# A change to a kernel

A Trainium2 kernel in raw Bass. Each change is traced through the code before it is run; then its result is given, and at the end why.

## The inputs

From the reference program:

~~~python
D_MODEL = 1024
BATCH = 1
SEQ = 2048
DEPTH = 1
CHUNK = 64
Q_BLOCK = 128
MIX_WIDTH = D_MODEL
DIFF_WIDTH = MIX_WIDTH // 2
HGRN_WIDTH = MIX_WIDTH - DIFF_WIDTH
DIFF_HEAD_DIM = 64
DIFF_HEADS = DIFF_WIDTH // (2 * DIFF_HEAD_DIM)
HGRN_EXPAND = 128
HGRN_HEADS = HGRN_WIDTH // HGRN_EXPAND
HGRN_DK = HGRN_EXPAND
HGRN_DV = HGRN_WIDTH // HGRN_HEADS
D_FF = ((8 * D_MODEL + 3 * 256 - 1) // (3 * 256)) * 256
NORM_EPS = 1e-6
IN_WIDTHS = (
    2 * DIFF_HEADS * DIFF_HEAD_DIM,
    2 * DIFF_HEADS * DIFF_HEAD_DIM,
    DIFF_HEADS * 2 * DIFF_HEAD_DIM,
    HGRN_HEADS * HGRN_DK,
    HGRN_HEADS * HGRN_DK,
    HGRN_HEADS * HGRN_DV,
    HGRN_HEADS * HGRN_DV,
)
D_IN = sum(IN_WIDTHS)
SPLIT_POINTS = tuple(int(v) for v in np.cumsum(IN_WIDTHS)[:-1])
kernel_name = "hymba_diffattn_hgrn2_trunk"
_drawn_inputs = setup_inputs
def setup_inputs(seed: int = 0) -> dict:
    key = jax.random.key(seed)
    ks = jax.random.split(key, 17)
    def normal(k, shape, scale):
        return jax.random.normal(k, shape, jnp.float32) * scale
    return {
        "x": normal(ks[0], (BATCH, SEQ, D_MODEL), 1.0),
        "attn_norm_g": 1.0 + normal(ks[1], (DEPTH, D_MODEL), 0.02),
        "w_in": normal(ks[2], (DEPTH, D_MODEL, D_IN), D_MODEL ** -0.5),
        "q_norm_g": 1.0 + normal(ks[3], (DEPTH, DIFF_HEAD_DIM), 0.02),
        "k_norm_g": 1.0 + normal(ks[4], (DEPTH, DIFF_HEAD_DIM), 0.02),
        "lambda_q1": normal(ks[5], (DEPTH, DIFF_HEAD_DIM), 0.1),
        "lambda_k1": normal(ks[6], (DEPTH, DIFF_HEAD_DIM), 0.1),
        "lambda_q2": normal(ks[7], (DEPTH, DIFF_HEAD_DIM), 0.1),
        "lambda_k2": normal(ks[8], (DEPTH, DIFF_HEAD_DIM), 0.1),
        "subln_g": 1.0 + normal(ks[9], (DEPTH, 2 * DIFF_HEAD_DIM), 0.02),
        "lower_bounds": normal(ks[10], (DEPTH, HGRN_HEADS * HGRN_DK), 0.1),
        "hgrn_norm_g": 1.0 + normal(ks[11], (DEPTH, HGRN_DV), 0.02),
        "w_out": normal(ks[12], (DEPTH, MIX_WIDTH, D_MODEL), MIX_WIDTH ** -0.5),
        "ffn_norm_g": 1.0 + normal(ks[13], (DEPTH, D_MODEL), 0.02),
        "w_gate": normal(ks[14], (DEPTH, D_MODEL, D_FF), D_MODEL ** -0.5),
        "w_up": normal(ks[15], (DEPTH, D_MODEL, D_FF), D_MODEL ** -0.5),
        "w_down": normal(ks[16], (DEPTH, D_FF, D_MODEL), D_FF ** -0.5),
    }
def setup_inputs(seed=0):
    import zlib
    import numpy as np
    out = dict(_drawn_inputs(seed))
    spreads = {}
    factors = {'q_norm_g': 4.432,
     'k_norm_g': 5.52,
     'lambda_q1': 8.0,
     'lambda_k2': 2.952,
     'subln_g': 4.934,
     'hgrn_norm_g': 6.869,
     'ffn_norm_g': 4.325}
    for name, (base, spread) in spreads.items():
        noise = np.random.default_rng([zlib.crc32(name.encode()), seed]).standard_normal(out[name].shape)
        drawn = base * np.exp(spread * noise) if base else spread * noise
        out[name] = __import__('jax').numpy.asarray(drawn.astype(out[name].dtype))
    for name, factor in factors.items():
        out[name] = (out[name] * factor).astype(out[name].dtype)
    return out
~~~

## The kernel

This version passes the check below. Parts that the changes do not touch are left out, as marked.

~~~python
import math
from contextlib import ExitStack
import concourse.bass as bass
from concourse import mybir
P = 128
D = 1024
SEQ = 2048
DH = 64
HEADS = 4
W = 512
D_FF = 2816
EPS = 1e-6
LINE = 512
LAM_INIT = 0.8 - 0.6
TB = 512
# ... lines 16 to 21 stand in the diff
HALF_SLABS = KS // 2
FS = D_FF // P
OPERANDS = 7
AT_B11, AT_T2, AT_T4, AT_T3, AT_T1, AT_B21, AT_B22 = range(OPERANDS)
AT_A11, AT_S2, AT_A22, AT_S3, AT_S1, AT_A12, AT_S4, AT_A21 = range(OPERANDS + 1)
FF_A11, FF_A12, FF_S2, FF_S3, FF_A22, FF_S1, FF_S4 = range(OPERANDS)
F32 = mybir.dt.float32
# ... lines 29 to 33 left out
    def __init__(self, sem, credit=0):
        self.sem, self.credit = sem, credit
    def wait(self, eng, value):
        eng.wait_ge(self.sem, value + self.credit)
class Alloc:
    used = 0
    def __init__(self, nc, ctx, prefix):
        self.nc, self.ctx, self.prefix = nc, ctx, prefix
    def place(self, name, shape, dt):
        size = -(-math.prod(shape[1:]) * (1 if dt == mybir.dt.uint8 else 4) // 32) * 32
        Alloc.used += size
        self.ctx.callback(Alloc.free, size)
        return self.ctx.enter_context(self.nc.sbuf_tensor(f"{self.prefix}_{name}", shape, dt))
    @staticmethod
    def free(size):
        Alloc.used -= size
    def sb(self, name, shape, dt=F32):
        gap = -Alloc.used % LINE
        if gap and math.prod(shape[1:]) * 4 >= LINE:
            self.place(f"{name}_gap", [P, gap // 4], F32)
        return self.place(name, shape, dt)
    def bank(self, name):
        return self.ctx.enter_context(self.nc.psum_tensor(f"{self.prefix}_{name}", [P, 512], F32))
    def sem(self, name):
        return self.ctx.enter_context(self.nc.semaphore(f"{self.prefix}_{name}"))
def make_constants(nc, ident, pair_sel, ones, eps):
    with ExitStack() as ctx:
        a = Alloc(nc, ctx, "const")
# ... lines 62 to 65 left out
        def _(pool):
            nc.gpsimd.memset(ident[:], 0.0).then_inc(ident_zeroed, 1)
            pool.wait_ge(ident_zeroed, 1)
            nc.gpsimd.affine_select(out=ident[:], in_=ident[:], compare_op=ALU.not_equal, fill=1.0, base=0,
                                    pattern=[[-1, P]], channel_multiplier=1)
        @block.vector
        def _(dve):
            nc.vector.memset(pair_sel[:], 0.0).then_inc(pair_zeroed, 1)
            nc.vector.memset(ones[:], 1.0)
            nc.vector.memset(eps[:], EPS)
            dve.wait_ge(pair_zeroed, 1)
            for m in range(2):
                part = slice(m * DH, (m + 1) * DH)
                nc.vector.memset(pair_sel[part, m:m + 1], 1.0)
def make_level_masks(nc, pool, masks, work, made):
# ... lines 81 to 87 stand in the diff
        nc.gpsimd.memset(work[:], 1.0).then_inc(made, 1)
        view = work[:].rearrange("p (a n j) -> p a n j", a=chunks, j=j)
        for base, sign, end in ((0, 1, 0), (j - 1, -1, 1)):
            pool.wait_ge(made, steps + end + 1)
            nc.gpsimd.affine_select(out=view, in_=view, compare_op=ALU.is_ge, fill=0.0, base=base,
                                    pattern=[[0, chunks], [-sign * 2 * j, P // (2 * j)], [0, j]],
                                    channel_multiplier=sign).then_inc(made, 1)
# ... lines 95 to 100 stand in the diff
        col = (2 * pair + f) * P
        sp.dma_start(dst[:, at], view[:, k * HALF_SLABS:(k + 1) * HALF_SLABS, col:col + P]).then_inc(sem, 16)
def sum_quadrants(nc, pool, f, made, done):
    nc.gpsimd.tensor_tensor(f[:, AT_S1], f[:, AT_A21], f[:, AT_A22], ALU.add).then_inc(made, 1)
    nc.gpsimd.tensor_tensor(f[:, AT_S3], f[:, AT_A11], f[:, AT_A21], ALU.subtract).then_inc(made, 1)
    pool.wait_ge(made, done + 1)
    nc.gpsimd.tensor_tensor(f[:, AT_S2], f[:, AT_S1], f[:, AT_A11], ALU.subtract).then_inc(made, 1)
    pool.wait_ge(made, done + 3)
    nc.gpsimd.tensor_tensor(f[:, AT_S4], f[:, AT_A12], f[:, AT_S2], ALU.subtract).then_inc(made, 1)
def store_ff_sums(sp, ff, q, ahead):
    half, q = divmod(q, FS)
    for at, src in zip((FF_S1, FF_S3, FF_S2, FF_S4), (ahead.ff_sum[:, 0, :], ahead.results[:, 1, :], ahead.ff_sum[:, 1, :], ahead.ff_sum[:, 2, :])):
        dst = ff[at][:, half * (SEQ // P // 4):(half + 1) * (SEQ // P // 4), q // 2, :]
        sp.dma_start(dst, src.rearrange("p (t n) -> p t n", n=P)).then_inc(ahead.ff_sums_stored, 16)
# ... lines 115 to 125 left out
class First:
    def __init__(self, a, landed, shared, lent):
        self.k_in, self.q_in, self.rf_in, self.rqk_in, self.small_in = landed
        self.shared, self.lent = shared, lent
        queries = lent[:, 1, :].rearrange("p (w m n) -> p w m n", w=2, m=2)
        self.q_hl, self.q_lh = queries[:, 0], queries[:, 1]
        self.v = lent[:, 0, :].bitcast(F32).rearrange("p (t n) -> p t n", n=P)
        self.k = a.sb("k", [P, 2, TB], F32R)
        self.rf = a.sb("rf", [P, HEADS, TB])
        self.lams = a.sb("lams", [P, 4, DH])
        self.g_col, self.rg_col = a.sb("g_col", [P, 1]), a.sb("rg_col", [P, 1])
    def rows(self, t):
        return self.shared[:, t, :].rearrange("p (h n) -> p h n", n=TB)
class Ahead:
    PLACES = 4
    def __init__(self, a, sems, shared, lent):
# ... lines 142 to 145 left out
        self.results = a.sb("results", [P, 4, TB])
        self.ff_sum = a.sb("ff_sum", [P, 4, TB])
# ... lines 148 to 153 left out
        self.parts = (slice(0, slabs // 2 + 1), slice(slabs // 2 + 1, slabs))
# ... lines 155 to 157 left out
    def quarter(self, k):
        j, side = divmod(k // self.PLACES, 2)
        return self.w_raw[k % self.PLACES][:, j, side * 512:(side + 1) * 512]
    def load_pieces(self, sp, w_down, places):
        view = w_down.rearrange("(s j p) n -> p s j n", j=2, p=P)
        for k in range(FS // 2):
            if k % self.PLACES in places:
                sp.dma_start(self.quarter(k), view[:, k, 0, 0:512]).then_inc(self.w_in[k], 16)
# ... lines 166 to 168 left out
def head_rows(scratch, h, base, tokens):
    return scratch[h * P + base:h * P + base + P, tokens].rearrange("(m p) n -> p m n", p=DH)
def load_queries(sp, mid, h, tokens, q_hl, q_lh, sem):
    for tile, names in ((q_hl, ("qk_hi", "qk_lo")), (q_lh, ("qk_lo", "qk_hi"))):
        for part, name in zip((slice(0, DH), slice(DH, P)), names):
            sp.dma_start(tile[part].bitcast(F32), head_rows(mid[name], h, 0, tokens)).then_inc(sem, 16)
def load_keys(sp, mid, h, tokens, dst, sem):
    for part, name in ((slice(0, DH), "qk_hi"), (slice(DH, P), "qk_lo")):
        sp.dma_start(dst[part].bitcast(F32), head_rows(mid[name], h, W, tokens)).then_inc(sem, 16)
def load_features(sp, scratch, b, dst, sem):
    sp.dma_start(dst, scratch[:, b * TB:(b + 1) * TB].rearrange("(h p) n -> p h n", p=P)).then_inc(sem, 16)
def project(nc, x, attn_g, w_in, q_g, k_g, ident, pair_sel, eps, out, masks, early, lambdas, subln_g, hgrn_g, w_out,
            out_operands):
    KH = KS // 2
    Q, K, V, HQ, HF, HI, HG = range(7)
    ORDER = (Q, K, HF, HQ, HG, HI, V)
# ... lines 185 to 195 left out
    with ExitStack() as ctx:
        a = Alloc(nc, ctx, "proj")
# ... lines 198 to 206 left out
        h_hi = [early.lent[:, 0:2].rearrange("p a (s n) -> p (a s) n", n=TB), a.sb("h_hi1", [P, KS, TB], F32R)]
        h_lo = [a.sb(f"h_lo{b}", [P, KS, TB], F32R) for b in range(2)]
# ... lines 209 to 216 left out
        stage = [[a.sb(f"stage{b}{k}", [P, SUB, TB]) for k in range(2)] for b in range(2)]
        mask_work = a.sb("mask_work", [P, masks.shape[2]])
        prod = [a.bank(f"prod{t}") for t in range(SUB)]
        turned = [a.bank(f"turned{b}") for b in range(2)]
        qk_turned = [a.bank(f"qk_turned{b}") for b in range(2)]
        first_banks = (prod, (*turned, *qk_turned))
        mask_step = a.sem("mask_step")
# ... lines 224 to 259 left out
        def destinations(gi):
            tok = slice(gi // len(ORDER) * TB, (gi // len(ORDER) + 1) * TB)
            def features(name, row=0):
                return out[name][row:row + W, tok].rearrange("(t p) n -> p t n", p=P)
            def tokens(name):
                return out[name][tok, :].rearrange("(t p) n -> p t n", p=P)
# ... lines 266 to 278 left out
        def _(sp):
            def load_x(nb, t):
                sp.dma_start(x_tok[:, t, :], x[nb * TB + t * P:nb * TB + (t + 1) * P, :]).then_inc(x_in[t], 16)
            def load_w(n):
                g, half = divmod(n % UNITS, 2)
                src = w_view[:, half * KH:(half + 1) * KH, ORDER[g] * W:(ORDER[g] + 1) * W]
                sp.dma_start(w_raw[n % 2][:], src).then_inc(w_in_sem[n % 2], 16)
            def store_last():
                gi = GROUPS - 1
                for t in range(SUB):
                    sp.wait_ge(tile_read, gi * SUB + t + 1)
                    row = (BLOCKS - 1) * TB + t * P
                    sp.dma_start(out["v"][row:row + P, :], stage[gi % 2][0][:, t, :]).then_inc(stored[gi % 2], 16)
            def copy_out_operands():
                for at, k, d in ((AT_B11, 0, 0), (AT_B21, 1, 0), (AT_B22, 1, 1)):
                    rows, cols = slice(k * D // 2, (k + 1) * D // 2), slice(d * 512, (d + 1) * 512)
                    sp.dma_start(out_operands[at].rearrange("p (s n) -> p s n", n=512),
                                 w_out[rows, cols].rearrange("(s p) n -> p s n", p=P)).then_inc(copied, 16)
            def load_piece(i):
                sp.wait_ge(piece_stored, 4 * 16 * i)
                src = w_out.rearrange("(k s p) n -> p k s n", k=2, p=P)[:, :, i, :]
                sp.dma_start(piece, src).then_inc(piece_in, 16)
            def store_piece(i):
                for n, (at, src) in enumerate(piece_results):
                    sp.wait_ge(piece_made, 4 * i + n + 1)
                    sp.dma_start(out_operands[at][:, i * 512:(i + 1) * 512], src).then_inc(piece_stored, 16)
            def load_early():
# ... lines 306 to 309 left out
                tokens = slice(0, TB)
# ... lines 311 to 318 left out
                load_features(sp, out["hk"], 0, early.rows(1), early.rqk_in)
                load_features(sp, out["hq"], 0, early.rows(0), early.rqk_in)
# ... lines 321 to 331 left out
            for m in range(2):
                part = slice(m * DH, (m + 1) * DH)
# ... lines 334 to 357 left out
                elif n > FIRST_PIECE and n % 8 == 4 and n // 8 <= HALF_SLABS:
                    store_piece(n // 8 - 1)
            store_last()
            for par in range(2):
                sp.wait_ge(stored[par], stores_before(GROUPS + par + GROUPS % 2))
            sp.wait_ge(copied, 3 * 16)
# ... lines 364 to 370 stand in the diff
                pool.wait_ge(piece_made, 4 * i + 1)
                nc.gpsimd.tensor_tensor(b12, b12, b11, ALU.subtract).then_inc(piece_made, 1)
                pool.wait_ge(piece_made, 4 * i + 2)
                nc.gpsimd.tensor_tensor(b22, b22, b12, ALU.subtract).then_inc(piece_made, 1)
                pool.wait_ge(piece_made, 4 * i + 3)
                nc.gpsimd.tensor_tensor(b21, b22, b21, ALU.subtract).then_inc(piece_made, 1)
        @block.scalar
        def _(act):
# ... lines 379 to 395 left out
            def first_h_high(half, s):
                act.wait_ge(first_turned, half * KS + s // 2 * 2 + 2)
                src = first_banks[half][s // 2][:, s % 2 * 2 * P:(s % 2 + 1) * 2 * P]
                nc.scalar.activation(h_hi[0][:, s, half * 2 * P:(half + 1) * 2 * P], src, ACT.Copy,
# ... lines 400 to 414 left out
            def finish(gi):
                first, second = stage[gi % 2]
# ... lines 417 to 428 left out
                for t in range(SUB):
# ... lines 430 to 432 left out
                    elif kind(gi) == HF:
                        nc.scalar.activation(first[:, t, :], prod[t][:], ACT.Sigmoid)
                        nc.scalar.activation(second[:, t, :], prod[t][:], ACT.Sigmoid, scale=-1.0).then_inc(tile_read, 1)
                    else:
                        nc.scalar.activation(first[:, t, :], prod[t][:], ACT.Copy).then_inc(tile_read, 1)
# ... lines 438 to 443 left out
            root_x(0, slice(0, 2))
# ... lines 445 to 450 left out
            root_x(0, slice(2, 4))
            for s in range(KS):
                first_h_high(1, s)
            for n in range(TOTAL):
# ... lines 455 to 460 left out
                if b + 1 < BLOCKS:
                    if u == SQUARE_UNIT:
                        for t in range(SUB):
                            square_x(b + 1, t)
                        root_x(b + 1, slice(0, SUB))
# ... lines 466 to 470 left out
        def _(dve):
# ... lines 472 to 474 left out
            def scale_x(step, nb, tiles):
# ... lines 476 to 478 left out
                for t in range(tiles.start, tiles.stop):
                    nc.vector.tensor_scalar(x_tok[:, t, :], x_tok[:, t, :], x_rrms[:, t:t + 1], None, ALU.mult).then_inc(x_scaled, 1)
            def first_h_low(half, s):
                dve.wait_ge(first_hi_made, half * KS + s // 2 * 2 + 2)
                src = first_banks[half][s // 2][:, s % 2 * 2 * P:(s % 2 + 1) * 2 * P]
                tok = slice(half * 2 * P, (half + 1) * 2 * P)
                nc.vector.scalar_tensor_tensor(out=h_lo[0][:, s, tok], in0=src, scalar=g_col[:, s:s + 1],
                                               in1=h_hi[0][:, s, tok].bitcast(F32), op0=ALU.mult,
                                               op1=ALU.subtract).then_inc(first_lo_made, 1)
            def h_low(nb, s):
                dve.wait_ge(h_hi_made, (nb - 1) * KS + s + 1)
                nc.vector.scalar_tensor_tensor(out=h_lo[nb % 2][:, s, :], in0=turned[s % 2][:], scalar=g_col[:, s:s + 1],
                                               in1=h_hi[nb % 2][:, s, :].bitcast(F32), op0=ALU.mult,
                                               op1=ALU.subtract).then_inc(h_lo_made, 1)
            def norm_low(gi):
                T = QK_GROUPS.index(gi) * SUB
                gain = qk_gs[:, kind(gi):kind(gi) + 1]
                for t in range(SUB):
                    dve.wait_ge(norm_hi_made, T + t + 1)
                    tok = slice(t * P, (t + 1) * P)
# ... lines 499 to 504 left out
            def finish(gi):
                first, second = stage[gi % 2]
                if kind(gi) in (Q, K):
                    T = QK_GROUPS.index(gi) * SUB
                    for t in range(SUB):
# ... lines 510 to 517 left out
                        nc.vector.tensor_tensor(qk_norm[:, t, :].rearrange("p (h n) -> p h n", n=DH),
                                                prod[t][:].rearrange("p (h n) -> p h n", n=DH),
                                                qk_rrms[:, t, :].unsqueeze(2).to_broadcast([P, W // DH, DH]),
                                                ALU.mult).then_inc(tile_read, 1)
                elif kind(gi) in (HQ, HG):
                    H = HANDED.index(gi) * SUB
                    for t in range(SUB):
                        dve.wait_ge(act_part, H + t + 1)
                        nc.vector.tensor_tensor(first[:, t, :], prod[t][:], second[:, t, :], ALU.mult).then_inc(tile_read, 1)
# ... lines 527 to 537 left out
            nc.vector.tensor_scalar(qk_gs[:, 0:1], qk_g[:, 0:1], DH ** -0.5, None, ALU.mult).then_inc(gain_scaled, 1)
# ... lines 539 to 621 left out
def mix_tokens(nc, mid, ident, eps, mask, mix, early, out_operands, first_full, first_full_in, first_b, first_b_in):
    C = P
    LEVELS = HGRN_LEVELS
    CH = TB // C
    HALF = HEADS // 2
    HC = HALF * CH
    RUN = C // 2
    UPDATES = LEVELS + 1
    FILLS = ([("diagonal", h, n) for h in range(2) for n in range(HALF)]
# ... lines 631 to 639 left out
    GROUP = 512 // P
    SPARE = RING - 1
# ... lines 642 to 645 left out
    TURNS = SEQ // 512
    FIRST_CHUNK_STEP = 3
# ... lines 648 to 654 left out
    runs, at = {}, 0
    for s in range(TOTAL):
# ... lines 657 to 659 left out
        for m in range(2):
            runs[s, m], key, left = [], 0, (s % STEPS + 1) * P
            while left:
                at %= banks
                n = min(banks - at, RUN_BANKS, -(-left // 512))
                width = min(left, n * 512)
                runs[s, m].append((at, key, width))
                at, key, left = at + n, key + width, left - width
# ... lines 668 to 673 left out
    for (s, m, r), n in RUN_AT.items():
        bank, _, width = runs[s, m][r]
        mine = range(bank, bank + -(-width // 512))
# ... lines 677 to 698 left out
    def chunks_at(s):
# ... lines 700 to 702 left out
        first = 2 * (j - FIRST_CHUNK_STEP)
        if 0 < h < HEADS and 0 <= first < CHUNKS:
            assert s not in LAST_TAKEN
            return [(h - 1, first), (h - 1, first + 1)]
# ... lines 707 to 715 left out
    with ExitStack() as ctx:
        a = Alloc(nc, ctx, "att")
        q_hl = [early.q_hl, a.sb("q_hl1", [P, 2, TB], F32R)]
        q_lh = [early.q_lh, a.sb("q_lh1", [P, 2, TB], F32R)]
        k_first = [early.k, a.sb("k_first1", [P, 2, TB], F32R)]
        k_rest = a.sb("k_rest", [P, 2, SEQ - TB], F32R)
# ... lines 722 to 743 left out
        ring = ctx.enter_context(nc.psum_tensor("att_ring", [P, RING * 512], F32))
        turned = [a.bank(f"turned{b}") for b in range(2)]
        out_bank = a.bank("out")
        r = Alloc(nc, ctx, "rec")
        rq, rk, rf = early.rows(0), early.rows(1), early.rf
        rv, rgate = (r.sb(n, [P, CH, W]) for n in ("v", "gate"))
        whole = [None] + [r.sb(f"whole{m}", [P, HEADS * TB >> m]) for m in range(1, LEVELS + 1)]
        rscore = r.sb("score", [P, HEADS, CH, C])
        k_tok = r.sb("k_tok", [P, CH, HEADS, C])
        state = r.sb("state", [P, HEADS, C])
        ro = r.sb("o", [P, CH, W])
        ro_sq = r.sb("o_sq", [P, W])
        ro_sumsq = r.sb("o_sumsq", [P, CH, HEADS])
        ro_rms = r.sb("o_rms", [P, CH * HEADS])
        ro_rrms = r.sb("o_rrms", [P, CH * HEADS])
        rg_col = early.rg_col
        fill_bank = r.bank("fill")
        fill_banks = [fill_bank[:], ring[:, SPARE * 512:(SPARE + 1) * 512]]
# ... lines 762 to 782 left out
        o_rms_made = a.sem("o_rms_made")
        o_rrms_made = a.sem("o_rrms_made")
        o_normed = a.sem("o_normed")
        staged = a.sem("staged")
        stored = [a.sem(f"stored{b}") for b in range(STAGES)]
        rf_in, rqk_in = early.rf_in, early.rqk_in
        rv_in, rgate_in = (r.sem(n) for n in ("v_in", "gate_in"))
# ... lines 790 to 795 stand in the diff
        r_squared = r.sem("squared")
        r_summed = r.sem("summed")
        r_gated = r.sem("gated")
        r_rms_made = r.sem("rms_made")
        r_rrms_made = r.sem("rrms_made")
        r_scaled = r.sem("scaled")
        first_summed = a.sem("first_summed")
# ... lines 803 to 813 left out
        def bank_of(n):
            return fill_banks[n % 2 if n < SPARE_FILLS else 0]
        def fill_at(*key):
            return FILLS.index(key)
        def half(t, side):
            return t[:, side * HALF:(side + 1) * HALF, :].rearrange("p h n -> p (h n)")
        def runs_of(t, side, m, right):
            return half(t, side).rearrange("p (n s j) -> p n s j", s=2, j=1 << m)[:, :, right, :]
        def factor(side, m, right):
            pairs = HC * (C >> m + 1)
            src = whole[m][:, side * 2 * pairs:(side + 1) * 2 * pairs] if m else half(rf, side)
            return src.rearrange("p (n s) -> p n s", s=2)[:, :, 1 - right].unsqueeze(2).to_broadcast([P, pairs, 1 << m])
        @block.sync
        def _(sp):
            def load_q(h, g):
                b = (h * TURNS + g) % 2
                load_queries(sp, mid, h, slice(g * TB, (g + 1) * TB), q_hl[b], q_lh[b], q_in[b])
            def load_first_k(h):
                load_keys(sp, mid, h, slice(0, TB), k_first[h % 2], k_first_in[h % 2])
            def load_rest_k(h):
                load_keys(sp, mid, h, slice(TB, SEQ), k_rest, k_rest_in)
            def load_v(h):
                src = mid["v"][:, h * P:(h + 1) * P].rearrange("(t p) n -> p t n", p=P)
                sp.dma_start(v[h % 2], src).then_inc(v_in[h % 2], 16)
            def load_tokens(tile, name, b, sem):
                sp.dma_start(tile[:], mid[name][b * TB:(b + 1) * TB, :].rearrange("(c p) n -> p c n", p=P)).then_inc(sem, 16)
            def store(h, c):
# ... lines 841 to 844 left out
                else:
                    dst = mix[W + (c - TURNS) * P:W + (c - TURNS + 1) * P, h * TB:(h + 1) * TB]
# ... lines 847 to 854 left out
            for h in range(HEADS):
# ... lines 856 to 880 left out
                if not last:
                    sp.wait_ge(fill_done, filled(h, fill_at("k", 1, CH - 1)))
                    load_features(sp, mid["hk"], h + 1, rk[:], rqk_in)
# ... lines 884 to 886 left out
                    load_features(sp, mid["hq"], h + 1, rq[:], rqk_in)
# ... lines 888 to 901 left out
        def _(pool):
            def product(h, m):
                src = whole[m][:] if m else rf[:].rearrange("p h n -> p (h n)")
                src = src.rearrange("p (n s) -> p n s", s=2)
                if m:
                    pool.wait_ge(whole_made, h * LEVELS + m)
                nc.gpsimd.tensor_tensor(whole[m + 1][:], src[:, :, 0], src[:, :, 1], ALU.mult).then_inc(whole_made, 1)
# ... lines 909 to 912 left out
            def gate(h):
                pool.wait_ge(rgate_in, 16 * (h + 1))
                pool.wait_ge(fill_read, filled(h, len(FILLS) - 1))
                if h + 1 < HEADS:
                    pool.wait_ge(combined, (h + 1) * STEPS - 1)
                nc.gpsimd.tensor_tensor(ro[:], ro[:], rgate[:], ALU.mult).then_inc(r_gated, 1)
            for h in range(HEADS):
# ... lines 920 to 923 left out
                for side in range(2):
                    pool.wait_ge(fill_done, filled(h, fill_at("diagonal", side, HALF - 1)))
                    nc.gpsimd.tensor_tensor(half(rq, side), half(rq, side), half(rf, side), ALU.mult).then_inc(q_ready[side], 1)
                for m in range(LEVELS):
                    for side in range(2):
# ... lines 929 to 931 left out
                        if m:
                            pool.wait_ge(k_ready[side], h * LEVELS + m)
                        nc.gpsimd.tensor_tensor(runs_of(rk, side, m, 0), runs_of(rk, side, m, 0), factor(side, m, 0), ALU.mult).then_inc(k_ready[side], 1)
                        pool.wait_ge(q_ready[side], h * UPDATES + m + 1)
                        nc.gpsimd.tensor_tensor(runs_of(rq, side, m, 1), runs_of(rq, side, m, 1), factor(side, m, 1), ALU.mult).then_inc(q_ready[side], 1)
                if h + 1 < HEADS:
                    pool.wait_ge(k_ready[1], (h + 1) * LEVELS)
# ... lines 939 to 942 left out
                    pool.wait_ge(fill_read, filled(h, len(FILLS) - 1))
# ... lines 944 to 948 left out
        def _(act):
# ... lines 950 to 981 left out
            def read_fill(h, n):
# ... lines 983 to 986 left out
                if kind == "k":
                    nc.scalar.activation(k_tok[:, c].rearrange("p h n -> p (h n)"), fill_bank[:], ACT.Copy).then_inc(fill_read, 1)
                    return
                if h * CH + c:
                    act.wait_ge(r_summed, h * CH + c)
                nc.scalar.activation(ro_sq[:], fill_bank[:], ACT.Square).then_inc(r_squared, 1)
                act.wait_ge(r_squared, h * CH + c + 1)
                nc.scalar.activation(ro[:, c], fill_bank[:], ACT.Copy).then_inc(fill_read, 1)
            def take_row_roots(h, first, end):
                act.wait_ge(o_squared, h * STEPS + end)
                nc.scalar.activation(o_rms[:, first:end], o_sumsq[:, first:end], ACT.Sqrt, bias=eps[:], scale=1.0 / P).then_inc(o_rms_made, 1)
            def take_roots(h, rows):
                act.wait_ge(r_summed, (h + 1) * CH)
                nc.scalar.activation(ro_rms[:], ro_sumsq[:].rearrange("p c h -> p (c h)"), ACT.Sqrt, bias=eps[:], scale=1.0 / C).then_inc(r_rms_made, 1)
                take_row_roots(h, 0, rows)
            def normalise(h, c):
# ... lines 1003 to 1006 left out
                else:
                    act.wait_ge(r_rrms_made, h + 1)
                    act.wait_ge(r_gated, h + 1)
                    head = c - TURNS
                    for t in range(CH):
                        part = ro[:, t, head * C:(head + 1) * C]
                        at = t * HEADS + head
# ... lines 1014 to 1016 left out
            for s in range(TOTAL + 2):
# ... lines 1018 to 1042 left out
                for head, c in chunks_at(s):
                    take_chunk(head, c)
                for head, c in chunks_at(s + 1) if s < TOTAL else ():
                    normalise(head, c)
        @block.vector
        def _(dve):
            def maximum(s, m):
                b = s % 2
                n_runs, final = len(runs[s, m]), neg_max[:, b, m:m + 1]
                for n, (bank, key, width) in enumerate(runs[s, m]):
                    dve.wait_ge(scored, RUN_AT[s, m, n] + 1)
                    dst = run_neg_max[:, b, m, n:n + 1] if n_runs > 1 else final
                    last = nc.vector.tensor_reduce(dst, ring[:, bank * 512:bank * 512 + width], AX.X, ALU.max, negate=True)
# ... lines 1056 to 1061 left out
            def combine(s):
# ... lines 1063 to 1068 left out
                nc.vector.scalar_tensor_tensor(out=ratio[:, b:b + 1], in0=total[:, b, 0:1], scalar=neg_lam[:],
                                               in1=inv[:, b, 1:2], op0=ALU.mult, op1=ALU.mult).then_inc(ratio_made, 1)
                dve.wait_ge(ratio_made, s + 1)
                n = (s % STEPS + 1) * P
                nc.vector.scalar_tensor_tensor(out=expo[b][:, 0, 0:n], in0=expo[b][:, 1, 0:n], scalar=ratio[:, b:b + 1],
                                               in1=expo[b][:, 0, 0:n], op0=ALU.mult, op1=ALU.add).then_inc(combined, 1)
            def read_fill(h, n):
                kind, side, at = FILLS[n]
                if kind in ("k", "output"):
                    return
# ... lines 1079 to 1091 stand in the diff
                else:
                    if h * CH + at:
                        dve.wait_ge(state_made, (h * CH + at) * (HEADS - 1))
                    dve.wait_ge(whole_made, (h + 1) * LEVELS)
                    for hh in range(HEADS):
                        last = nc.vector.scalar_tensor_tensor(out=state[:, hh, :], in0=state[:, hh, :],
                                                              scalar=whole[LEVELS][:, hh * CH + at:hh * CH + at + 1],
                                                              in1=fill_bank[:, hh * C:(hh + 1) * C], op0=ALU.mult, op1=ALU.add)
                        last.then_inc(state_made if hh < HEADS - 1 else fill_read, 1)
                    dve.wait_ge(r_squared, h * CH + at + 1)
                    nc.vector.tensor_reduce(ro_sumsq[:, at], ro_sq[:].rearrange("p (h n) -> p h n", n=C), AX.X, ALU.add).then_inc(r_summed, 1)
            def invert_roots(h, rows):
# ... lines 1104 to 1106 left out
                nc.vector.reciprocal(o_rrms[:, 0:rows], o_rms[:, 0:rows]).then_inc(o_rrms_made, 1)
# ... lines 1108 to 1110 left out
            def normalise_late(c):
                h = HEADS - 1
                if c < TURNS:
                    dve.wait_ge(o_rrms_made, HEADS + (c == TURNS - 1))
                    dve.wait_ge(o_squared, h * STEPS + (c + 1) * GROUP)
                    for t in range(c * GROUP, (c + 1) * GROUP):
                        nc.vector.tensor_scalar(o_all[h % 2][:, t, :], o_all[h % 2][:, t, :], o_rrms[:, t:t + 1], None,
                                                ALU.mult).then_inc(late_scaled, 1)
                else:
                    dve.wait_ge(r_rrms_made, HEADS)
                    dve.wait_ge(r_gated, HEADS)
                    head = c - TURNS
                    for t in range(CH):
                        part = ro[:, t, head * C:(head + 1) * C]
# ... lines 1125 to 1130 stand in the diff
            nc.vector.memset(early_rows[0:1].bitcast(F32), 1.0).then_inc(masks_made, 1)
            nc.vector.memset(late_keys[0:1].bitcast(F32), MASKED).then_inc(masks_made, 1)
            dve.wait_ge(small_in, 16 * 6)
            for n in range(2):
                nc.vector.tensor_tensor_reduce(out=lams[:, 2 * n, :], in0=lams[:, 2 * n, :], in1=lams[:, 2 * n + 1, :], scale=1.0,
                                               scalar=0.0, op0=ALU.mult, op1=ALU.add, accum_out=lam_dots[:, n:n + 1]).then_inc(chain, 1)
            nc.vector.tensor_scalar(g_col[:], g_col[:], 1.0 - LAM_INIT, None, ALU.mult).then_inc(chain, 1)
# ... lines 1138 to 1167 left out
        def _(pe):
            def score(s, m):
                j = s % STEPS
                q, b = slice(j % GROUP * P, (j % GROUP + 1) * P), s // GROUP % 2
                for n, (bank, key, width) in enumerate(runs[s, m]):
                    if freed[s, m, n]:
                        pe.wait_ge(exp_made, freed[s, m, n])
                    if (s, m, n) == first_spare[s // STEPS]:
                        pe.wait_ge(fill_read, filled(s // STEPS, SPARE_FILLS - 1))
                    for k in range(key, key + width, 512):
                        wide = min(512, key + width - k)
                        at = bank * 512 + k - key
                        dst = ring[:, at:at + wide]
                        keys = k_rest[:, m, k - TB:k - TB + wide] if k >= TB else k_first[s // STEPS % 2][:, m, 0:wide]
# ... lines 1182 to 1189 left out
            def turn(s, g):
# ... lines 1191 to 1194 left out
                for t in range(tiles_in(s, g)):
                    key = (g * GROUP + t) * P
                    last = pe.transpose(turned[slot % 2][:, t * P:(t + 1) * P], expo[s % 2][:, 0, key:key + P], ident[:])
# ... lines 1198 to 1208 left out
            def turn_chunk(h, c):
# ... lines 1210 to 1214 left out
                else:
                    pe.wait_ge(r_scaled, (h * HEADS + c - TURNS + 1) * CH)
                open_slot(slot)
                for t in range(GROUP):
                    src = o_all[h % 2][:, c * GROUP + t, :] if c < TURNS else ro[:, t, (c - TURNS) * C:(c - TURNS + 1) * C]
                    last = pe.transpose(turned[slot % 2][:, t * P:(t + 1) * P], src, ident[:])
                last.then_inc(slot_turned, 1)
            def fill(h, n):
                kind, side, at = FILLS[n]
                out = bank_of(n)
                if n == 1:
                    if h:
                        pe.wait_ge(exp_made, spare_free[h])
                elif filled(h, n) > 2:
# ... lines 1229 to 1251 stand in the diff
                            pe.wait_ge(k_ready[s], h * LEVELS + LEVELS)
                    for head in range(HEADS):
                        last = pe.transpose(fill_bank[:, head * C:(head + 1) * C], rk[:, head, at * C:(at + 1) * C], ident[:])
                elif kind == "output":
                    if at == 0:
                        pe.wait_ge(rv_in, 16 * (h + 1))
                        for s in range(2):
                            pe.wait_ge(q_ready[s], h * UPDATES + UPDATES)
                    for head in range(HEADS):
                        mine = slice(head * C, (head + 1) * C)
                        pe.matmul(fill_bank[:, mine], rscore[:, head, at], rv[:, at, mine], start=True, stop=False)
                        last = pe.matmul(fill_bank[:, mine], rq[:, head, at * C:(at + 1) * C], state[:, head, :], start=False, stop=True)
                else:
                    for head in range(HEADS):
                        mine = slice(head * C, (head + 1) * C)
                        last = pe.matmul(fill_bank[:, mine], k_tok[:, at, head, :], rv[:, at, mine], start=True, stop=True)
                last.then_inc(fill_done, 1)
            pe.wait_ge(masks_made, 4)
            for s in range(TOTAL + 2):
# ... lines 1271 to 1276 left out
                        pe.wait_ge(k_first_in[h % 2], 32 * (h // 2 + 1))
                    if j == GROUP:
                        pe.wait_ge(k_rest_in, 32 * (h + 1))
                    if j % GROUP == 0:
                        pe.wait_ge(q_in[s // GROUP % 2], 64 * (s // GROUP // 2 + 1))
                    score(s, 0)
                if s >= 2:
# ... lines 1284 to 1289 stand in the diff
                if live:
                    score(s, 1)
                for g in groups[:2]:
                    turn(s - 1, g)
                if fills:
                    fill(h, 2 * j + 1)
                if j == 1 and live:
# ... lines 1297 to 1302 left out
                for head, c in chunks_at(s):
                    turn_chunk(head, c)
def feed(nc, x, mix, ffn_g, w_gate, w_up, ident, eps, x_mid, out_operands, operands, ff, first_full, first_full_in,
# ... lines 1306 to 1317 left out
    with ExitStack() as ctx:
        a = Alloc(nc, ctx, "feed")
# ... lines 1320 to 1322 left out
        b_hi = [a.sb(f"b_hi{i}", [P, HALF_SLABS * TB], F32R) for i in range(OPERANDS)]
        b_lo = [*first_b, *(a.sb(f"b_lo{i}", [P, HALF_SLABS * TB], F32R)[:] for i in range(len(first_b), OPERANDS))]
        results = [a.sb("results0", [P, 4, TB]), ahead.results]
        silu = a.sb("silu", [P, 4, TB])
# ... lines 1327 to 1335 left out
        x_bank = [a.bank(f"x_bank{k}") for k in range(2)]
        y_bank, z_bank, v_bank = a.bank("y_bank"), a.bank("z_bank"), a.bank("v_bank")
        turned = [a.bank(f"turned{b}") for b in range(2)]
# ... lines 1339 to 1399 left out
        def _(sp):
# ... lines 1401 to 1433 left out
            def store_t(p, first, end):
                for n in range(first, end):
                    at, src = ((AT_T3, t3[:]), (AT_T1, results[1][:, 1, :]), (AT_T2, results[1][:, 3, :]), (AT_T4, results[1][:, 2, :]))[n]
                    sp.wait_ge(t_made, 4 * p + n + 1)
                    sp.dma_start(operand_of(p, at), src).then_inc(t_stored, 16)
# ... lines 1439 to 1441 left out
            def store(g, tile):
                src = ff11() if tile == TILE11 else result(g, tile)
                at = {TILE11: FF_A11, TILE21: FF_A12, TILE22: FF_A22}[tile]
                sp.wait_ge(used, 4 * g + tile + 1)
                sp.dma_start(ff_place(g, at), src.rearrange("p (t n) -> p t n", n=P)).then_inc(stored[tile], 16)
# ... lines 1447 to 1529 left out
        def _(act):
            def high(g, batch):
                first, end, sums, after = ((0, 2, 3, 2), (2, 4, 3, 4), (4, 7, 4, 7))[batch]
# ... lines 1533 to 1535 left out
                nc.scalar.activation(a_hi[:, first:end], full[g % 2][:, first:end], ACT.Copy).then_inc(a_hi_made, 1)
# ... lines 1537 to 1574 left out
            def read_slab(p, s):
# ... lines 1576 to 1579 left out
                src = turned[s % 2][:].rearrange("p (k f n) -> p k f n", k=2, n=P)
                for k in range(2):
                    slab = k * HALF_SLABS + s
                    nc.scalar.activation(quads[:, k, :, s, :], src[:, k], ACT.Copy, scale=g_col[:, slab:slab + 1]).then_inc(slab_read, 1)
# ... lines 1584 to 1640 left out
        def _(dve):
            def low(g, batch):
                first, end = ((0, 2), (2, 4), (4, 7))[batch]
# ... lines 1644 to 1649 left out
            def use(g, tile):
# ... lines 1651 to 1659 left out
                elif not is_up(g):
                    dve.wait_ge(sigmoid_made, 4 * ups_before(g) + tile + 1)
                    nc.vector.tensor_tensor(silu[:, tile, :], result(g, tile), silu[:, tile, :], ALU.mult).then_inc(used, 1)
                else:
# ... lines 1664 to 1668 left out
                    nc.vector.tensor_tensor(dst, result(g, tile), silu[:, tile, :], ALU.mult).then_inc(used, 1)
# ... lines 1670 to 1814 left out
def down(nc, ff, w_down, x_mid, y, stored, ahead):
# ... lines 1816 to 1829 left out
    with ExitStack() as ctx:
# ... lines 1831 to 1875 left out
        def out_place(n):
            o, q = divmod(n, PAIRS)
            row, col = ENDS[o]
            first = (2 * q + row) * P
# ... lines 1880 to 1888 left out
        def _(sp):
# ... lines 1890 to 1902 left out
            def load_x(n):
                rows, cols = out_place(n)
# ... lines 1905 to 1907 left out
                sp.dma_start(x_tile[e % OUTS][:], x_mid[rows, cols]).then_inc(x_in[e % OUTS], 16)
            def store(n):
                rows, cols = out_place(n)
                e = out_index(n)
                sp.wait_ge(evicted, n - PAIRS + 1)
                sp.dma_start(y[rows, cols], x_tile[e % OUTS][:]).then_inc(stored[e % OUTS], 16)
# ... lines 1914 to 2063 left out
def hybrid_trunk_kernel(nc, x, attn_norm_g, w_in, q_norm_g, k_norm_g, lambda_q1, lambda_k1, lambda_q2, lambda_k2,
                        subln_g, lower_bounds, hgrn_norm_g, w_out, ffn_norm_g, w_gate, w_up, w_down, out):
    def scratch(name, shape):
        return nc.dram_tensor(name, shape, F32).ap()
# ... lines 2068 to 2075 left out
    out_operands = scratch("out_operands", (OPERANDS, P, HALF_SLABS * TB))
    operands = scratch("operands", (2, OPERANDS, P, HALF_SLABS * TB))
    ff = scratch("ff", (OPERANDS, P, SEQ // P // 2, FS // 2, P))
    with ExitStack() as ctx:
        a = Alloc(nc, ctx, "all")
        ident, ones = (a.sb(n, [P, P]) for n in ("ident", "ones"))
# ... lines 2082 to 2086 left out
        ahead_sems = [a.sem(f"ahead{n}") for n in range(Ahead.sems_needed())]
        make_constants(nc, ident, pair_sel, ones, eps)
        with ExitStack() as whole:
            lending = Alloc(nc, whole, "lend")
            shared = lending.sb("shared", [P, 2, HEADS * TB])
            lent = lending.sb("lent", [P, 3, HALF_SLABS * TB], F32R)
            first_full = shared[:].rearrange("p a (b s n) -> p (a b) s n", s=HALF_SLABS, n=P)
# ... lines 2094 to 2100 stand in the diff
                nc.gpsimd.sem_clear(range(ahead_sems[-1].num + 1, last_spent + 1))
                mix_tokens(nc, mid, ident, eps, masks, mix, early, out_operands, first_full, first_full_in, first_b, first_b_in)
            ahead = Ahead(Alloc(nc, whole, "ahead"), ahead_sems, shared, lent)
            feed(nc, x[0], mix, ffn_norm_g[0], w_gate[0], w_up[0], ident, eps, x_mid, out_operands, operands, ff, first_full,
                 first_full_in, first_b, first_b_in, ahead, w_down[0])
            down(nc, ff, w_down[0], x_mid, out[0], y_stored, ahead)
_INS = ['x', 'attn_norm_g', 'w_in', 'q_norm_g', 'k_norm_g', 'lambda_q1', 'lambda_k1', 'lambda_q2', 'lambda_k2',
        'subln_g', 'lower_bounds', 'hgrn_norm_g', 'w_out', 'ffn_norm_g', 'w_gate', 'w_up', 'w_down']
_OUTS = [((1, 2048, 1024), 'float32')]
def kernel(**inputs):
# ... lines 2111 to 2116 left out
    for name in _INS:
        a = _np.ascontiguousarray(inputs[name])
        arrays[f"in_{name}_dram"] = a
        args.append(nc.dram_tensor(f"in_{name}_dram", a.shape, _mybir.dt.from_np(a.dtype), kind="ExternalInput").ap())
    for i, (shape, dtype) in enumerate(_OUTS):
        dt = _mybir.dt.from_np(_np.dtype(dtype))
        args.append(nc.dram_tensor(f"out_{i}_dram", shape, dt, kind="ExternalOutput").ap())
# ... lines 2124 to 2127 left out
~~~

## The check

Each version is built for the chip and then run in the instruction-level simulator with its race detector on. The run must end, and the outputs must be finite and agree with the reference within bounds. A version can fail by a data race, a semaphore race, a deadlock, NaN or inf, wrong values, a read of memory that it has not written, or a refusal by the build. The simulator fills memory that was never written with NaN and refuses most reads of bytes that still belong to an earlier tile. The race detector takes semaphore waits and drains, with what follows from them, as order. Queue order serves between TensorE's matmuls and transposes, except in the row-tile case below; on another engine it does not order a compute instruction's write after an earlier compute instruction's read, whatever the distance. It also counts as data races, when nothing orders them, two engines on one PSUM bank and 32-partition quadrant, reads included; two matmuls from different row tiles of one tiling mode into one bank and quadrant; and two Pool instructions in which different Q7 cores both read or both write the same 16 partitions, the cores being counted from each operand's start partition. A wait on an engine's compute instruction covers its earlier compute instructions. Most reads of SBUF or PSUM bytes last written under another tensor's name are refused, padding included.

## Change 1, to the kernel above

~~~diff
--- before.py
+++ after.py
@@ -16,6 +16,8 @@
 BLOCKS = SEQ // TB
 SUB = TB // P
 HGRN_LEVELS = P.bit_length() - 1
+GRID = 32
+LOW_LEVELS = GRID.bit_length() - 1
 KS = D // P
 UC = 256
 UT = UC // P
@@ -81,7 +83,7 @@
     width = masks.shape[2]
     chunks = width // (P // 2)
     steps = 0
-    for m in range(masks.shape[1]):
+    for m in range(LOW_LEVELS):
         j = 1 << m
         if steps:
             pool.wait_ge(made, steps)
@@ -95,6 +97,14 @@
         pool.wait_ge(made, steps + 3)
         nc.gpsimd.tensor_copy(masks[:, m, :], work[:]).then_inc(made, 1)
         steps += 4
+    pool.wait_ge(made, steps)
+    nc.gpsimd.memset(work[:], 0.0).then_inc(made, 1)
+    pool.wait_ge(made, steps + 1)
+    view = work[:].rearrange("p (c n) -> p c n", n=P)
+    nc.gpsimd.affine_select(out=view, in_=view, compare_op=ALU.not_equal, fill=1.0, base=0, pattern=[[0, width // P], [-1, P]],
+                            channel_multiplier=1).then_inc(made, 1)
+    pool.wait_ge(made, steps + 2)
+    nc.gpsimd.tensor_copy(masks[:, LOW_LEVELS, :], work[:]).then_inc(made, 1)
 def load_quadrants(sp, source, pair, dst, sem):
     view = source.rearrange("(s p) n -> p s n", p=P)
     for at, k, f in ((AT_A21, 0, 1), (AT_A22, 1, 1), (AT_A11, 0, 0), (AT_A12, 1, 0)):
@@ -364,7 +374,7 @@
         @block.gpsimd
         def _(pool):
             make_level_masks(nc, pool, masks, mask_work, mask_step)
-            pool.wait_ge(mask_step, 4 * masks.shape[1])
+            pool.wait_ge(mask_step, 4 * LOW_LEVELS + 3)
             for i in range(HALF_SLABS):
                 pool.wait_ge(piece_in, 16 * (i + 1))
                 nc.gpsimd.tensor_tensor(mask_work[:], b22, b12, ALU.subtract).then_inc(piece_made, 1)
@@ -790,6 +800,7 @@
         whole_made = r.sem("whole_made")
         fill_done = r.sem("fill_done")
         fill_read = r.sem("fill_read")
+        scores_cleared = r.sem("scores_cleared")
         q_ready = [r.sem(f"q_ready{h}") for h in range(2)]
         k_ready = [r.sem(f"k_ready{h}") for h in range(2)]
         state_made = r.sem("state_made")
@@ -1079,13 +1090,18 @@
                 src = bank_of(n)
                 dve.wait_ge(fill_done, filled(h, n))
                 if kind == "diagonal":
-                    nc.vector.tensor_tensor(rscore[:, side * HALF + at], src.rearrange("p (c t) -> p c t", t=C),
-                                            ident[:].unsqueeze(1).to_broadcast([P, CH, C]), ALU.mult).then_inc(fill_read, 1)
+                    nc.vector.copy_predicated(rscore[:, side * HALF + at], mask[:, LOW_LEVELS].rearrange("p (c t) -> p c t", t=C),
+                                              src.rearrange("p (c t) -> p c t", t=C)).then_inc(fill_read, 1)
                 elif kind == "level":
                     dve.wait_ge(fill_read, filled(h, n) - 1)
                     dst = rscore[:, side * HALF:(side + 1) * HALF].rearrange("p h c (n s j) -> p (h c n) s j", s=2, j=1 << at)[:, :, 1, :]
-                    if at == LEVELS - 1:
-                        nc.vector.tensor_copy(dst[0:RUN], src[0:RUN].rearrange("p (n j) -> p n j", j=RUN)).then_inc(fill_read, 1)
+                    if at >= LOW_LEVELS:
+                        j, whole_rows = 1 << at, rscore[:, side * HALF:(side + 1) * HALF].rearrange("p h c n -> p (h c) n")
+                        for n in range(C // (2 * j)):
+                            rows = slice(2 * j * n, 2 * j * n + j)
+                            last = nc.vector.tensor_copy(whole_rows[rows, :, 2 * j * n + j:2 * j * (n + 1)],
+                                                         src[rows].rearrange("p (c n j) -> p c n j", c=HC, j=j)[:, :, n, :])
+                        last.then_inc(fill_read, 1)
                         return
                     nc.vector.copy_predicated(dst, mask[:, at].rearrange("p (n j) -> p n j", j=1 << at),
                                               src.rearrange("p (n j) -> p n j", j=1 << at)).then_inc(fill_read, 1)
@@ -1125,6 +1141,10 @@
                         at = t * HEADS + head
                         nc.vector.tensor_scalar(part, part, ro_rrms[:, at:at + 1], None, ALU.mult).then_inc(late_scaled, 1)
             nc.vector.memset(state[:], 0.0)
+            nc.vector.memset(rscore[:], 0.0).then_inc(scores_cleared, 1)
+            for bank in fill_banks:
+                nc.vector.memset(bank, 0.0).then_inc(scores_cleared, 1)
+            dve.wait_ge(scores_cleared, 3)
             nc.vector.memset(early_rows[:].bitcast(F32), 0.0).then_inc(masks_made, 1)
             nc.vector.memset(late_keys[:].bitcast(F32), 0.0).then_inc(masks_made, 1)
             dve.wait_ge(masks_made, 2)
@@ -1229,23 +1249,28 @@
                     pe.wait_ge(fill_read, filled(h, n) - (2 if 0 < n < SPARE_FILLS else 1))
                 if kind == "diagonal":
                     head = side * HALF + at
-                    for c in range(CH):
-                        tok = slice(c * C, (c + 1) * C)
-                        last = pe.matmul(out[:, tok], rk[:, head, tok], rq[:, head, tok], start=True, stop=True)
+                    for at in range(0, TB, GRID):
+                        tok, rows = slice(at, at + GRID), slice(at % C, at % C + GRID)
+                        last = pe.matmul(out[rows, tok], rk[:, head, tok], rq[:, head, tok], start=True, stop=True, tile_position=(0, rows.start))
                 elif kind == "level":
                     pe.wait_ge(q_ready[side], h * UPDATES + at + 1)
                     if at:
                         pe.wait_ge(k_ready[side], h * LEVELS + at)
                     for hc in range(HC):
                         head, c = side * HALF + hc // CH, hc % CH
-                        tok = slice(c * C, (c + 1) * C)
-                        queries = rq[:, head, tok].rearrange("p (n s j) -> p n s j", s=2, j=1 << at)[:, :, 1, :]
-                        if at == LEVELS - 1:
-                            earlier = slice(c * C, c * C + RUN)
-                            last = pe.matmul(out[0:RUN, hc * RUN:(hc + 1) * RUN], rk[:, head, earlier], queries, start=True, stop=True)
+                        j = 1 << at
+                        if at >= LOW_LEVELS:
+                            for n in range(C // (2 * j)):
+                                first = 2 * j * n
+                                last = pe.matmul(out[first:first + j, hc * RUN + n * j:hc * RUN + (n + 1) * j], rk[:, head, c * C + first:c * C + first + j],
+                                                 rq[:, head, c * C + first + j:c * C + first + 2 * j], start=True, stop=True)
                             continue
-                        dst = out[:, hc * RUN:(hc + 1) * RUN].rearrange("p (n j) -> p n j", j=1 << at)
-                        last = pe.matmul(dst, rk[:, head, tok], queries, start=True, stop=True)
+                        for n in range(C // GRID):
+                            first = c * C + n * GRID
+                            queries = rq[:, head, first:first + GRID].rearrange("p (n s j) -> p n s j", s=2, j=j)[:, :, 1, :]
+                            dst = out[n * GRID:(n + 1) * GRID, hc * RUN + n * GRID // 2:hc * RUN + (n + 1) * GRID // 2]
+                            last = pe.matmul(dst.rearrange("p (n j) -> p n j", j=j), rk[:, head, first:first + GRID], queries,
+                                             start=True, stop=True, tile_position=(0, n * GRID))
                 elif kind == "k":
                     if at == 0:
                         for s in range(2):
@@ -1284,6 +1309,8 @@
                     for g in range(behind(s - 2), groups_of(s - 2)):
                         weigh(s - 2, g)
                 if fills:
+                    if s == 0:
+                        pe.wait_ge(scores_cleared, 3)
                     if j == 0:
                         pe.wait_ge(rqk_in, 32 * (h + 1))
                     fill(h, 2 * j)
@@ -2094,7 +2121,7 @@
             first_b = [lent[:, i, :] for i in range(3)]
             with ExitStack() as both:
                 early = First(Alloc(nc, both, "early"), early_in, shared, lent)
-                masks = Alloc(nc, both, "level").sb("masks", [P, HGRN_LEVELS, HEADS // 2 * TB // 2], mybir.dt.uint8)
+                masks = Alloc(nc, both, "level").sb("masks", [P, LOW_LEVELS + 1, HEADS // 2 * TB // 2], mybir.dt.uint8)
                 last_spent = project(nc, x[0], attn_norm_g[0], w_in[0], q_norm_g[0], k_norm_g[0], ident, pair_sel, eps, mid, masks,
                                      early, (lambda_q1[0], lambda_k1[0], lambda_q2[0], lambda_k2[0]), subln_g[0], hgrn_norm_g[0],
                                      w_out[0], out_operands)
~~~

### Trace

**Step 1. The hunks.**
- H1: `GRID = 32`, `LOW_LEVELS = 5` (32 has bit length 6).
- H2: the mask loop runs m = 0..4 instead of 0..6.
- H3: three new Pool instructions build an identity pattern in `work` and copy it to `masks[:, 5, :]` (uint8), on `made`.
- H4: the Pool wait on `mask_step` becomes 23.
- H5: new semaphore `scores_cleared`.
- H6: the diagonal read becomes `copy_predicated`; levels 5 and 6 become partition-sliced `tensor_copy` calls in a loop over `n`.
- H7: VectorE memsets `rscore`, `fill_bank` and the spare bank of `ring`, then waits for 3.
- H8: diagonal and low-level matmuls become 32-column tiles; levels 5 and 6 become slices; loops reuse the names `at` and `n`.
- H9: TensorE waits `scores_cleared >= 3` at s = 0.
- H10: `masks` shrinks to [128, 6, 512].

**Step 2. Mask counts (H2–H4, H10).** The width is `HEADS // 2 * TB // 2` = 512. Each level adds 4, so `steps` = 20 after five levels. The wait for 20 covers the last copy's read of `work`. The memset gives 21, `affine_select` waits 21 and gives 22, the copy waits 22 and gives 23. The closing wait is 4·5+3 = 23, so `mask_work` is reused only after the copy. The select's expression is p − n over a view [128, 4, 128]; `not_equal` keeps 0 off the diagonal and fills 1 where p = n. `mask[:, 5]` is an identity per chunk, with 512/128 = 4 = `CH`. All operands start at partition 0.

**Step 3. Diagonal matmuls.** `at` runs 0..480 in steps of 32. Trip 0 writes rows 0:32, columns 0:32. Trip at = 96 writes rows 96:128, columns 96:128 with tile (0, 96). Trip at = 128 returns to rows 0:32, columns 128:160; trip 480 writes rows 96:128, columns 480:512. K stays 128, so every matmul uses row tile 0, and the conflict between row tiles cannot arise. The Trainium skill, "TensorE: Matmul & The Clock Gate", states that the column position must equal the output's start partition at 0/32/64/96; `rows.start` is exactly that. Each matmul has `start=True` and overwrites its block. Rebinding `at` is harmless, since `head` is computed first and only `last.then_inc(fill_done, 1)` follows.

**Step 4. Diagonal read.** Does the predicated copy read unwritten PSUM? It reads the whole bank, of which this fill wrote only 16 blocks. H7 zeroes both banks, so every byte has a writer under its own tensor's name (`fill_bank`, `ring`). Only p = n elements are copied, and (p, c·128+p) lies in the block of quadrant p/32. The mask and destination start at partition 0, and only `src` is in PSUM.

**Step 5. Stale scores.** The old multiply rewrote every element of `rscore` for each h; now unwritten positions keep old data. A pair (key p, query t) with p < t belongs to the level of its highest differing bit, and each level rewrites its pairs for every h. Pairs with p = t come from the diagonal. Pairs with p > t are written by no masked copy and no level-5 or level-6 slice, so they hold the zero from H7 throughout.

**Step 6. Low levels, m = 0..4.** For hc and n, the output is rows 32n:32n+32, columns hc·64+16n..+16, fed by the right-hand queries of that 32-token block. In the old layout, column hc·64 + pair·j + jj held pair index `pair`. Block n holds pairs from 16n/j onward, so its first column is hc·64+16n: the same place. The mask keeps rows in the pair's own left run, within 2j ≤ 32 rows, so inside the same quadrant block. For m = 4, hc = 7, n = 3: columns 496:512, the end of the bank.

**Step 7. Levels 5 and 6.** At m = 5, j = 32 and n = 0, 1. The outputs are rows 0:32 at columns hc·64..+32 and rows 64:96 at hc·64+32..+64. Keys are 0:32 and 64:96; queries 32:64 and 96:128. No `tile_position` is given; how the builder then places an output starting at partition 64 is not printed, and no printed line contradicts the matching rule. The reader takes `src[rows]` as [c = 8, n = 2, j = 32], index n, into columns 32:64 and 96:128 of `rscore`: the same blocks. At m = 6, j = 64 and n = 0, which reproduces the removed special case. In the reader, `n` is rebound only after `src` and both waits have used it, and the function returns; one `fill_read` increment remains per fill. The two copies write disjoint partitions. In `fill`, `out` and the waits precede the rebinding of `n`.

**Step 8. The new memsets against TensorE.** Does a matmul touch either bank before its memset ends? The fill matmuls follow `pe.wait_ge(scores_cleared, 3)`. But `score(0, 0)` is issued before that wait and writes `ring`. With `at = 0`, run (0, 0) has 128 keys and takes bank 0. The definition of `banks` is left out. The printed wait at `first_spare[s // STEPS]` for `filled(.., SPARE_FILLS - 1)` holds the first score run into bank `SPARE` until the spare fills are read, which follows the memsets. Bank 0 is a different 2 KiB bank from bank `RING - 1`. The Trainium skill, "PSUM — Partial Sum Buffer", makes the collision a matter of bank and quadrant, so this pair does not collide. The memsets write fp32, a legal PSUM dtype for VectorE.

**Step 9. The memsets against VectorE and ScalarE.** `dve.wait_ge(scores_cleared, 3)` orders all three before the later `copy_predicated` into `rscore`. Three increments exist in total, so both waits are met only by the full count. ScalarE's printed reads of `fill_bank` belong to "k" and "output" fills; their wait on `fill_done` is in lines left out. TensorE reads `rscore` in "output" fills, after its own wait for 3. `memset(state[:])` is now covered by that wait too.

**Step 10. Write after read on `rscore` across h.** The diagonal copy of h+1 waits `fill_done` for its fill, which covers TensorE's earlier output matmuls of h. Against level copies of h on the same engine, that fill's matmuls waited on `fill_read`, and the elements differ. A level copy keeps `dve.wait_ge(fill_read, filled(h, n) - 1)`. No wait was removed with the replaced blocks.

**Step 11. Resources.** One more semaphore is allocated after `sem_clear`. That clear covers the range `project` spent, and nothing printed shows a limit being reached. SBUF shrinks by 512 bytes per partition.

**Step 12. Weighing.** Counts agree, layouts match, and the values are the same dot products. The riskiest new access is the memset of the spare `ring` bank together with the whole-bank predicated reads. They are closed by `pe.wait_ge(scores_cleared, 3)` and the `first_spare` wait. The remaining doubts are a build refusal over the tile placement or the semaphore count, neither shown by printed lines. The forecast is a pass.

Verdict before the run: it passes the check (chance of passing: 72 in 100).

### Result

The version passed the check. It also gave the right result on a Trainium2 chip.

## Why change 1 passed

A near version read memory that it had not written, or went out of bounds:

~~~text
RuntimeError: Attempt to read data for psum tensor rec_fill (id: 13) accessed memory that's potentially conflicting with
  - proj_qk_turned1 (line 58, 
~~~

From that version to this one:

~~~diff
--- before.py
+++ after.py
@@ -1143,5 +1143,7 @@
             nc.vector.memset(state[:], 0.0)
             nc.vector.memset(rscore[:], 0.0).then_inc(scores_cleared, 1)
-            dve.wait_ge(scores_cleared, 1)
+            for bank in fill_banks:
+                nc.vector.memset(bank, 0.0).then_inc(scores_cleared, 1)
+            dve.wait_ge(scores_cleared, 3)
             nc.vector.memset(early_rows[:].bitcast(F32), 0.0).then_inc(masks_made, 1)
             nc.vector.memset(late_keys[:].bitcast(F32), 0.0).then_inc(masks_made, 1)
@@ -1308,4 +1310,6 @@
                         weigh(s - 2, g)
                 if fills:
+                    if s == 0:
+                        pe.wait_ge(scores_cleared, 3)
                     if j == 0:
                         pe.wait_ge(rqk_in, 32 * (h + 1))
~~~

The most fragile place is the whole-bank read after a partial fill. The diagonal matmuls now write 16 blocks of 32×32, a quarter of the bank, while `copy_predicated` reads all of `src`. With `bank_of(0)` the first fill lands in `fill_bank`, and the other three quarters have no writer under the name `rec_fill`. The check refuses most reads of bytes last written under another tensor's name, this `copy_predicated` read included, and that rule decides the case. The near version's message shows it: a read of `rec_fill` conflicting with `proj_qk_turned1`, likely at that first diagonal copy; the message names no instruction.

The line `nc.vector.memset(bank, 0.0).then_inc(scores_cleared, 1)` writes both banks under their own names, and `dve.wait_ge(scores_cleared, 3)` puts that before the copy. The memsets bring a new hazard, VectorE and TensorE on one bank and quadrant, a collision by the Trainium skill's page "PSUM — Partial Sum Buffer". `pe.wait_ge(masks_made, 4)` before TensorE's loop already closes it, since all four printed `masks_made` increments follow `dve.wait_ge(scores_cleared, 3)` on VectorE; `pe.wait_ge(scores_cleared, 3)` at s = 0 states the order again. A version with the memsets and without that wait is not run.

The kernel before the change needed none of this, because four matmuls into `out[:, tok]` filled all 512 columns on 128 partitions. The masks select only written elements, so on a chip the stale bytes would likely never reach `rscore` (not run).

The trace in hindsight. Step 4 decided it, finding the whole-bank read and the memsets that give every byte a writer under its own name; step 8 added the TensorE wait. Steps 8 and 12 missed `pe.wait_ge(masks_made, 4)`, which by the printed increments already holds all of TensorE's loop, `score(0, 0)` included, until the memsets end. Step 7 rested on unprinted builder behaviour for the output at partition 64 without `tile_position`. Step 8 rested on the left-out `banks` and `first_spare`, step 9 on ScalarE's left-out `fill_done` wait, and step 11 on an unprinted semaphore count. The build, the race detector and the correct chip result settle the tile placement, the semaphore count and the spare-bank order for this version.

To carry over. When a change shrinks matmuls to blocks of a PSUM bank while the reader still reads the whole bank through a mask, check who wrote the remaining bytes under that tensor's name before the first read. Where a VectorE memset supplies them, check that TensorE waits for it before its first write to that bank.
